# A change to a kernel

A Trainium2 kernel in raw Bass. Each change is traced through the code before it is run; then its result is given, and at the end why.

## The inputs

From the reference program:

~~~python
D_MODEL = 1024
BATCH = 1
SEQ = 512
DEPTH = 2
HEAD_DIM = 64
RET_HEADS = 8
DIL_HEADS = 8
SB_HEADS = D_MODEL // HEAD_DIM
RET_WIDTH = RET_HEADS * HEAD_DIM
DIL_WIDTH = DIL_HEADS * HEAD_DIM
SB_WIDTH = SB_HEADS * HEAD_DIM
HYB_IN = 4 * RET_WIDTH + 3 * DIL_WIDTH
D_FF = 2816
BLOCK = 128
RET_CHUNK = 128
RET_ROPE_THETA = 10000.0
ROPE_THETA = 500000.0
ROPE_DIM = HEAD_DIM // 4
DILATED_PATTERNS = ((128, 1), (512, 4), (2048, 16))
NORM_EPS = 1e-6
GN_EPS = 1e-5
N_EVEN = (DEPTH + 1) // 2
N_ODD = DEPTH // 2
MIX_WIDTH = D_MODEL
POOL_WIDTH = D_MODEL // 2
POOL_WINDOWS = (2, 4, 8, 16)
POOL_GROUPS = len(POOL_WINDOWS)
POOL_GC = POOL_WIDTH // POOL_GROUPS
NSA_HEADS = (MIX_WIDTH - POOL_WIDTH) // HEAD_DIM
KV_GROUPS = 2
HEADS_PER_GROUP = NSA_HEADS // KV_GROUPS
N_BRANCH = 3
CMP_LEN = 32
CMP_STRIDE = 16
SEL_LEN = 64
SEL_TOPN = 16
WINDOW = 512
Q_BLOCK = 128
D_FF_2 = 4 * D_MODEL
ROPE_THETA_2 = 10000.0
EPS = 1e-6
NEG = -1e30
FORCED_SCORE = 1e4
def setup_inputs(seed=0):
    out = dict(first_inputs(seed))
    for name, value in second_inputs(seed + 1).items():
        if name != "x":
            out[name + "_2"] = value
    return out
def setup_inputs(seed=0):
    import zlib
    import numpy as np
    out = dict(_drawn_inputs(seed))
    spreads = {}
    factors = {'ffn1_norm': 3.903,
     'ffn2_norm': 5.185,
     'ret_gn': 6.666,
     'final_norm': 2.67,
     'b_mod_2': 2.736,
     'norm1_2': 6.794,
     'q_norm_2': 8.0,
     'k_norm_2': 8.0}
    for name, (base, spread) in spreads.items():
        noise = np.random.default_rng([zlib.crc32(name.encode()), seed]).standard_normal(out[name].shape)
        drawn = base * np.exp(spread * noise) if base else spread * noise
        out[name] = __import__('jax').numpy.asarray(drawn.astype(out[name].dtype))
    for name, factor in factors.items():
        out[name] = (out[name] * factor).astype(out[name].dtype)
    return out
~~~

## The kernel

This version passes the check below. Parts that the changes do not touch are left out, as marked.

~~~python
from contextlib import ExitStack
import numpy as np
import concourse.bass as bass
from concourse import mybir
P = 128
SEQ = 512
D = 1024
KC = D // P
TB = SEQ // P
HD = 64
DEPTH = 2
D_FF = 2816
D_FF_2 = 4096
RET_W = 512
SLAB = 2048
FF_CHUNKS = D_FF // P
FF2_HALF = D_FF_2 // P // 2
N_CMP, CMP_LEN, CMP_STRIDE = 31, 32, 16
POOL_WINDOWS = (2, 4, 8, 16)
NEG = -1e30
EPS, GN_EPS = 1e-6, 1e-5
# ... lines 22 to 27 left out
CONST_COLS = {}
PARAM_COLS = {}
def layout(table, items):
    at = 0
    for name, width in items:
# ... lines 33 to 46 left out
class Cursor:
    def __init__(self):
        self.slab = 0
        self.proj = 0
# ... lines 51 to 61 left out
        self.rope = 0
# ... lines 63 to 68 left out
        self.attg = 0
        self.yt = 0
# ... lines 71 to 78 stand in the diff
        for i in range(lo, hi):
            step(i, i)
# ... lines 81 to 86 left out
def hybrid_stack_kernel(nc, A, out, stop=None):
    def slab_cols(w, c0, c1):
        return ("cols", w, c0, c1)
    phases = []
# ... lines 91 to 97 left out
    for l in range(L):
        ffn(3 * l, wslice("ffn1_w_in", l), wslice("ffn1_w_out", l))
        phases.append(("norm", 3 * l + 1, None))
        if l % 2 == 0:
            w = A["hyb_w_in"][0]
            def turn(*chunks, of):
                phases.append(("rope", [8 + i for i in chunks]) + of)
            of = ("rot", "cos", "sin")
            phases.append(("projT", w, [0, 256, 512], 8, None))
            turn(0, 1, of=of)
            phases.append(("projT", w, [768], 14, None))
            turn(2, 3, of=of)
            phases.append(("projT", w, [1536], 16, None))
            turn(4, 5, of=of)
# ... lines 112 to 129 stand in the diff
            w = A["sb_w_in"][0]
            for half in range(2):
                o = 512 * half
                phases.append(("projT", w, [o, o + 256, 1024 + o, 1280 + o], 8, HD ** -0.5))
                phases.append(("projV", w, [2048 + o, 2304 + o], 0))
# ... lines 135 to 161 left out
            phases.append(("outp", wslice("w_ff2_2", l), half * FF2_HALF, FF2_HALF // 2, ("mod", l, 5), "act"))
    if stop is not None:
# ... lines 164 to 170 stand in the diff
        place = [16512]
        def sb(name, shape, dt=F32, at=None):
            words = int(np.prod(shape[1:]))
            offset = place[0] if at is None else at
            t = nc.alloc_sbuf_tensor_at(name, shape, dt, offset=offset)
            if at is None:
# ... lines 177 to 182 left out
        w_hi = sb("w_hi", [P, 2, SLAB], F32R)
        w_lo = sb("w_lo", [P, 2, SLAB], F32R)
        h_hi = sb("h_hi", [P, KC, SEQ], F32R)
        h_lo = sb("h_lo", [P, KC, SEQ], F32R)
# ... lines 187 to 192 left out
        nbuf = sb("nbuf", [P, 2, SEQ])
# ... lines 194 to 201 left out
        gates = sb("gates", [P, TB, 24])
        small = sb("small", [P, 64])
        rcol = sb("rcol", [P, TB])
# ... lines 205 to 210 stand in the diff
        w2 = sb("w2", [P, 2, HD])
        hid = sb("hid", [P, 2, 32])
        k_cmp = sb("k_cmp", [P, 2, 32])
        v_cmp = sb("v_cmp", [P, 2, 4 * HD])
        p_cmp = nbuf[:, :, :].rearrange("p a t -> p (a t)").rearrange("p (i h n) -> p i h n", i=TB, h=8)
        assert place[0] <= 229368, place[0]
        ps = ctx.enter_context(nc.psum_tensor("ps", [P, 8, SEQ], F32))
        mod_rows = nc.dram_tensor("mod_rows", (DEPTH * 6, D), F32, kind="Internal").ap()
        def C(name, lo=0, n=None):
            at, width = CONST_COLS[name]
            return consts[:, at + lo:at + (width if n is None else lo + n)]
        def PR(name, i, n=1):
            at, _ = PARAM_COLS[name]
# ... lines 224 to 267 left out
        THREE = ((0, 0), (0, 1), (1, 0))
        def proj_piece_T(pe, e, bank, piece, inc, ks=range(KC), before=None, after=None):
# ... lines 270 to 281 left out
        def keep_warm(pe, bank, n=1):
            for _ in range(n):
                pe.matmul(ps[:, bank], h_hi[:, 0, 0:P], h_hi[:, 0], start=True, stop=True)
# ... lines 285 to 315 left out
        def pe_proj(pe, c, n, kind):
# ... lines 317 to 322 left out
            def step(j, e):
# ... lines 324 to 327 left out
                bank = 4 + 2 * ((q0 + e) % 2)
                if kind == "G":
                    wbuf, hbuf = (w_hi, w_lo), (h_hi, h_lo)
                    for k in range(KC):
                        for m, (a, b) in enumerate(THREE):
                            mm = pe.matmul(ps[0:24, bank], wbuf[a][:, (s0 + e) % 2, k * 256:k * 256 + 24], hbuf[b][:, k],
                                           start=(k == 0 and m == 0), stop=(k == KC - 1 and m == 2))
                    mm.then_inc(s["slab_used"], 1)
# ... lines 336 to 340 left out
                width = 256
                wbuf, hbuf = (w_hi, w_lo), (h_hi, h_lo)
                for t in range(TB):
                    o = ps[:, bank + t // 2, (t % 2) * 256:(t % 2) * 256 + width]
                    for k in range(KC):
                        for m, (a, b) in enumerate(THREE):
                            mm = pe.matmul(o, hbuf[b][:, k, t * P:(t + 1) * P],
                                           wbuf[a][:, (s0 + e) % 2, k * 256:k * 256 + width],
                                           start=(k == 0 and m == 0), stop=(k == KC - 1 and m == 2))
                mm.then_inc(s["slab_used"], 1)
# ... lines 351 to 353 left out
                    step(j, j)
                lo = 2 - q0
# ... lines 356 to 361 stand in the diff
            def products(e, half, d, first, final):
                for m, (a, b) in enumerate(THREE):
                    at = half * D + d * P
                    mm = pe.matmul(ps[:, d], wbuf[a][:, (s0 + e) % 2, at:at + P],
# ... lines 366 to 368 left out
            def begin(j):
                pe.wait_ge(s["w_lo_done"], j + (s0 + 1))
# ... lines 371 to 376 left out
            pe.wait_ge(s["evac_act"], c.proj - 1)
            pe.wait_ge(s["evac_dve"], c.proj - 1)
            for d in early:
                products(0, 0, d, True, False)
            pe.wait_ge(s["evac_act"], c.proj)
            pe.wait_ge(s["evac_dve"], c.proj)
            for d in (last_banks, last_banks + 1):
                products(0, 0, d, True, False)
            for d in range(KC):
                mm = products(0, 1, d, False, False)
            mm.then_inc(s["slab_used"], 1)
            def step(j, e):
                begin(j)
                for half in range(2):
                    for d in range(KC):
                        mm = products(e, half, d, False, False)
                mm.then_inc(s["slab_used"], 1)
            first_then_pairs(pe, 1, n - 1, step)
            begin(n - 1)
            for d in update_order(c):
                products(n - 1, 0, d, False, False)
                mm = products(n - 1, 1, d, False, True)
                mm.then_inc(s["slab_used" if d == update_order(c)[-1] else "bank_done"], 1)
# ... lines 400 to 403 left out
        def beside_proj(eng, c, n, last, step_work, split, a_split=None):
# ... lines 405 to 407 left out
            if a_split is None:
                run_steps(eng, c, n, last, step)
            else:
                first_then_pairs(eng, 0, n - 1, lambda j, e: step(j, e, True))
                a_split(eng, c, 0, 0, n)
                a_split(eng, c, 1, 1, n)
# ... lines 414 to 429 stand in the diff
                              ALU.subtract).then_inc(s["a_lo_done"], 1)
        def beside_outp(eng, c, n, last, split, a_split, begun):
            s0 = c.slab
# ... lines 433 to 436 left out
            def step(j, e, more, ahead):
                eng.wait_ge(s["slab_used"], j + (s0 + 1))
# ... lines 439 to 449 left out
        def pe_rope(pe, c, xs, rot):
            for i, (x, o) in enumerate(xs):
                n = c.rope + i
                if n >= 2:
                    pe.wait_ge(s["rope_sin"], n - 1)
                pe.matmul(o, C(rot), x, start=True, stop=True).then_inc(s["rope_rot"], 1)
            c.rope += len(xs)
# ... lines 457 to 463 stand in the diff
                eng.wait_ge(s["rope_cos"], n + 1)
                eng.wait_ge(s["rope_sin"], n + 1)
                eng.tensor_tensor(x, xc, xs_, ALU.add).then_inc(s["rope_done"], 1)
            c.rope += len(xs)
        def hn_width(x):
            return [(b, min(P, x.shape[-1] - b * P)) for b in range((x.shape[-1] + P - 1) // P)]
        def pe_hn_sum(pe, c, sqs, col):
            c.hnsq += len(sqs)
            pe.wait_ge(s["hn_sq"], c.hnsq)
            for j, x in enumerate(sqs):
                for b, m in hn_width(x):
                    at = col + 8 * j + 2 * b
                    mm = pe.matmul(ps[0:m, 3, at:at + 2], x[:, b * P:b * P + m], C("head_cols"), start=True, stop=True)
            mm.then_inc(s["hn_sum"], 1)
# ... lines 478 to 481 left out
        def dve_hn_factor(eng, c, m, w, col, upto=None, eps=EPS):
            c.hnb += 1
            ms, y, u = (hn_s[0:m, a, 0:w] for a in range(3))
            eng.wait_ge(s["hn_sum"], c.hnb if upto is None else upto)
            link(eng, eng.tensor_scalar(ms, ps[0:m, 3, col:col + w], eps, None, ALU.add), "hn_ms")
            eng.wait_ge(s["hn_rms"], c.hnb)
            link(eng, eng.reciprocal(y, y))
# ... lines 489 to 495 stand in the diff
                at = 8 * j + 2 * b
                mm = pe.matmul(o[:, b * P:b * P + m], r[0:m, at:at + 2].rearrange("p h d -> p (h d)"),
                               C("ident")[0:m, 0:m], start=True, stop=True)
            mm.then_inc(s["hn_bcast"], 1)
        def dve_hn_scale(eng, c, x, o, gain):
            c.hn += 1
            eng.wait_ge(s["hn_bcast"], c.hn)
            eng.scalar_tensor_tensor(x, x, gain, o, ALU.mult, ALU.mult).then_inc(s["hn_done"], 1)
        def att_jobs(spec):
            return [(g, h) for g in range(len(spec["groups"])) for h in range(8)]
        def qk_rows(h):
            return slice((h % 2) * HD, (h % 2) * HD + HD)
        def s_bank(a):
            return ps[:, (0, 1, 7)[a % 3]]
# ... lines 510 to 513 left out
        def pe_attention(pe, c, spec):
# ... lines 515 to 517 left out
            for g, (I, br, first, last) in enumerate(spec["groups"]):
                if last:
                    y_at[8 * g + 7 + 7] = I
            done = 0
            for i in range(n + 9):
                if i < n:
                    g, h = jobs[i]
                    I, br = spec["groups"][g][:2]
# ... lines 526 to 532 stand in the diff
                    I = spec["groups"][g][0]
                    a = c.att + i - 2
                    if a >= 2:
                        pe.wait_ge(s["att_pt"], a - 1)
                    keep_warm(pe, 2 + a % 2, 2)
# ... lines 538 to 542 left out
                if 3 <= i <= n + 2:
                    g, h = jobs[i - 3]
                    I, br = spec["groups"][g][:2]
# ... lines 546 to 549 left out
                    for b in range(I + 1):
                        mm = pe.matmul(ps[:, 4 + ag % 2, h * HD:(h + 1) * HD], scr[:, 4 + a % 2, b * P:(b + 1) * P],
                                       spec["v"](br, h, b), start=(b == 0), stop=(b == I))
                    mm.then_inc(s["att_o"], 1)
# ... lines 554 to 623 left out
        def dve_group(eng, c, spec, g):
# ... lines 625 to 631 left out
                link(eng, eng.tensor_tensor(rec, rec, spec["gate"](I, br), ALU.mult))
# ... lines 633 to 635 left out
            ins = eng.tensor_tensor(dst.rearrange("p (h d) -> p h d", h=8), o,
# ... lines 637 to 644 left out
        def link(eng, ins, also=None):
            name = "dve_chain" if eng is nc.vector or "Vector" in type(eng).__name__ else "act_chain"
            if also is not None:
                name = also
            links[name] = links.get(name, 0) + 1
            ins.then_inc(s[name], 1)
            eng.wait_ge(s[name], links[name])
        @block.sync
        def _(sp):
            c = Cursor()
            sp.dma_start(params[:, :], A["params"]).then_inc(s["in_loaded"], 16)
            def rows(w):
# ... lines 657 to 669 left out
            for pi, ph in enumerate(phases):
                if ph[0] == "proj":
                    kind, w, off = ph[2][0]
                    def fill(dst, j):
# ... lines 674 to 679 left out
                    load(len(ph[2]), fill)
                elif ph[0] == "outp":
                    w, c0, n = ph[1:4]
                    def fill(dst, j):
                        wr = w.rearrange("(k p) n -> k p n", p=P)
                        return [(dst[:, a * D:(a + 1) * D],
# ... lines 686 to 692 stand in the diff
                            return [(d3[:, a * 4:a * 4 + 4, :], rows(ph[1])[:, a * 4:a * 4 + 4, col:col + 256])
                                    for a in range(2)]
                        load(1, fill)
                elif ph[0] == "projG":
                    def fill(dst, j):
# ... lines 698 to 701 left out
                elif ph[0] == "rope" and not decays_asked:
                    decays_asked = True
                    sp.wait_ge(s["x_ready"], KC * sum(q[0] == "outp" for q in phases[:pi]))
                    sp.dma_start(scr[:, 0:8], A["decays"].rearrange("h p t -> p h t")).then_inc(s["dec_loaded"], 16)
                elif ph[0] == "nsa_pre" and ph[2] == 0:
                    l = ph[1]
                    before = phases[:pi]
                    sp.wait_ge(s["x_ready"], KC * sum(q[0] == "outp" or q[2:] == ("final",) for q in before))
                    for g in range(2):
                        rows_g = slice(g * HD, g * HD + HD)
                        sp.dma_start(scr[rows_g, 4:12].rearrange("p a t -> p (a t)").rearrange("p (b l o) -> p b l o", b=2, l=CMP_LEN),
                                     A["cmp_w1_2"][l].rearrange("b (l d) o -> d b l o", d=HD)).then_inc(s["cm_w"], 16)
                        sp.dma_start(w2[rows_g], A["cmp_w2_2"][l].rearrange("b d o -> d b o")).then_inc(s["cm_w"], 16)
                    sp.wait_ge(s["h_lo_done"], KC * sum(q[0] == "norm" and q[2] != "final" for q in before))
                    sp.dma_start(pool_w, A["pool_w_2"][l].rearrange("g c d -> c g d")).then_inc(s["cm_w"], 16)
            sp.wait_ge(s["x_ready"], KC * sum(ph[0] == "outp" or ph[2:] == ("final",) for ph in phases))
# ... lines 718 to 737 stand in the diff
            "v": lambda br, h, b: nsa_v[:, b, br * P + (h // 4) * HD:br * P + (h // 4) * HD + HD],
        }
# ... lines 740 to 745 stand in the diff
        sb_scr = scr[:, :, :].rearrange("p a t -> p (a t)")
        sb_at = {0: 0, 1: SEQ, 3: SEQ + 3 * P, 2: 2 * SEQ}
        def sb_packed(kind, h, J):
            at = (2 * kind + h % 2) * (2 * SEQ + 2 * P) + sb_at[J]
            return sb_scr[:, at:at + SEQ - J * P]
# ... lines 751 to 763 left out
        def windows(kv):
            return scr[:, 2 * kv:2 * kv + 2].rearrange("p a t -> p (a t)")[:, 0:CMP_LEN * N_CMP].rearrange(
# ... lines 766 to 783 stand in the diff
                    split(eng, c.slab + 2, c.slab)
                else:
                    c.late_split = lambda n=c.slab: split(eng, n + 2, n)
                if ph[0] == "projG":
                    if mine == 0:
                        eng.copy(gates_T, ps[0:24, bank]).then_inc(s[name], 1)
                    else:
                        eng.wait_ge(s[name], c.proj)
                        eng.sem_inc(s[name], 1)
# ... lines 793 to 803 stand in the diff
                    eng.wait_ge(s["rstd_done"], c.norm)
                    for b in range(TB):
                        dst, src = evac_projection(ph, i, bank, b // 2)
                        ins = eng.mul(dst[:, b % 2], src[:, b % 2], rcol[:, b:b + 1])
                    ins.then_inc(s[name], 1)
                else:
                    if c.proj:
                        eng.wait_ge(s[name], c.proj)
                    eng.sem_inc(s[name], 1)
                c.slab += 1
                c.proj += 1
        def wait_projections(eng, c):
            eng.wait_ge(s["evac_act"], c.proj)
            eng.wait_ge(s["evac_dve"], c.proj)
        @block.tensor
        def _(pe):
            c = Cursor()
            pe.wait_ge(s["in_loaded"], 32)
            for ph in phases:
# ... lines 823 to 846 left out
                elif ph[0] == "rope":
                    pe.wait_ge(s["evac_dve"], c.proj - 1)
                    pe_rope(pe, c, rope_xs(c, ph[1]), ph[2])
# ... lines 850 to 872 stand in the diff
                        pe.wait_ge(s["ret_copy"], 4)
                        for g in (0, 1):
                            pe.matmul(ps[:, g], C("bones"), act[:, g], start=True, stop=True).then_inc(s["ret_mean"], 1)
                    elif step == 1:
                        pe_hn_sum(pe, c, [nbuf[:, 0], nbuf[:, 1]], 0)
                        pe.wait_ge(s["ret_cen"], 2)
                        for g in (2, 3):
                            pe.matmul(ps[:, g - 2], C("bones"), act[:, g], start=True, stop=True).then_inc(s["ret_mean"], 1)
                    elif step == 2:
# ... lines 882 to 894 stand in the diff
                    pe_attention(pe, c, dil_spec)
                    pe.wait_ge(s["yt_y"], c.yt)
                elif ph[0] == "stick":
                    wait_projections(pe, c)
                    b0, h0 = c.sb, c.sbh
                    def sb_z(h, J):
# ... lines 901 to 903 left out
                        pe.matmul(sb_bank(b)[:, 0:SEQ - J * P], act[qk_rows(h), K0 + h // 2, J * P:(J + 1) * P],
                                  act[qk_rows(h), Q0 + h // 2, J * P:], start=True, stop=True).then_inc(s["sb_z"], 1)
                    def sb_a(h, J):
                        b = b0 + 4 * h + 3 - J
                        W = SEQ - J * P
# ... lines 909 to 911 left out
                        mm = pe.matmul(o[:, 0:W], C("neg_tri"), sp_of(J), start=False, stop=(J == 3),
                                       skip_group_check=True)
                        if J < 3:
                            if J < 2:
                                pe.wait_ge(s["sb_sum"], 2 * (h0 + h) + 2 - J)
                            mm = pe.matmul(o[:, P:W], C("neg_one"), sp_of(3) if J == 2 else sb_tail(J),
                                           start=False, stop=True, skip_group_check=True)
                        mm.then_inc(s["sb_a"], 1)
                    def sb_o(h):
                        pe.wait_ge(s["sb_cut"], b0 + 4 * h + 4)
                        pair = (h0 + h) // 2
                        if h % 2 == 0 and pair >= 2:
                            pe.wait_ge(s["sb_y"], pair - 1)
                        for J in range(TB):
                            mm = pe.matmul(ps[qk_rows(h), 4 + pair % 2, J * P:], head_v[:, J, h * HD:(h + 1) * HD],
# ... lines 927 to 1039 left out
        def _(eng):
# ... lines 1041 to 1046 left out
            for pi, ph in enumerate(phases):
                last = pi == last_slabs
                if ph[0] == "norm":
# ... lines 1050 to 1068 left out
                    if ph[2] not in (None, "final"):
                        for i, k in enumerate(c.order):
                            eng.wait_ge(s["h_full"], KC * (c.hnorms - 6) + i + 1)
                            at = ph[2][0] * 48 + ph[2][1] * KC + k
# ... lines 1073 to 1079 left out
                elif ph[0] == "proj":
                    def work(j, e, bank, split):
                        q = c.proj + e
                        eng.wait_ge(s["slab_used"], j + (c.slab + 1))
                        if split:
                            split()
                        if ph[1] == "swiglu":
                            eng.wait_ge(s["gate_normed"], j + (c.proj - c.relus + 1))
                            eng.activation(stage[:, q % 2, 0:SEQ], stage[:, q % 2, 0:SEQ], ACT.Silu
                                           ).then_inc(s["evac_act"], 1)
                        else:
                            eng.wait_ge(s["evac_dve"], j + (c.proj - 1))
                            eng.activation(stage[:, q % 2].rearrange("p (a t) -> p a t", a=2), ps[:, bank:bank + 2],
                                           ACT.Relu).then_inc(s["evac_act"], 1)
                    n = len(ph[2])
                    c.relus = c.proj - c.swiglus
                    beside_proj(eng, c, n, last, work, split_hi, a_split_hi)
# ... lines 1097 to 1102 stand in the diff
                    if c.pending_split and phases[pi + 1:] and phases[pi + 1][0] == "proj":
                        c.pending_split()
                        c.pending_split = None
                elif ph[0] in ("projT", "projV", "projG"):
# ... lines 1107 to 1112 stand in the diff
                        eng.activation(act[:, 16:20], act[:, 16:20], ACT.Silu).then_inc(s["ret_gate"], 1)
                    if step in (1, 2):
                        act_hn_root(eng, c, P, 16)
                    if step in (0, 1):
                        if step == 1:
                            eng.wait_ge(s["hn_sum"], 1)
                        for i in range(2):
                            g = 2 * step + i
                            eng.wait_ge(s["ret_cen"], g + 1)
                            eng.activation(nbuf[:, i], act[:, g], ACT.Square).then_inc(s["hn_sq"], 1)
# ... lines 1123 to 1128 left out
                elif ph[0] == "stick":
# ... lines 1130 to 1132 left out
                    def sb_abs(i):
                        b, W = b0 + i, SEQ - (3 - i % 4) * P
# ... lines 1135 to 1138 left out
                    def sb_exp(i):
                        b, W = b0 + i, SEQ - (3 - i % 4) * P
                        eng.wait_ge(s["sb_abs"], b + 1)
                        eng.activation(sb_u(b, W), sb_u(b, W), ACT.Exp, scale=-1.0).then_inc(s["sb_e"], 1)
                    def sb_ln(i):
                        b, W = b0 + i, SEQ - (3 - i % 4) * P
# ... lines 1145 to 1222 left out
        def _(eng):
# ... lines 1224 to 1226 left out
            for g in range(DEPTH * 6):
# ... lines 1228 to 1253 left out
                if part == 5:
# ... lines 1255 to 1259 left out
                    for half in range(2):
                        scale = mods[:, l * 48 + (3 * half + 1) * KC:l * 48 + (3 * half + 2) * KC]
                        eng.tensor_scalar(gmod[:, l, half], scale, 1.0, None, ALU.add).then_inc(s["gmod_one"], 1)
                        eng.wait_ge(s["gmod_one"], 2 * l + half + 1)
                        ins = eng.tensor_tensor(gmod[:, l, half], gmod[:, l, half],
                                                PR("norms", (7 + 2 * l + half) * KC, KC), ALU.mult)
# ... lines 1266 to 1268 left out
            n_sum = n_tail = 0
            for pi, ph in enumerate(phases):
# ... lines 1271 to 1277 stand in the diff
                    u = act[:, 8 + g]
                    cur, span = u, 1
                    for a in range(g + 1):
                        nxt = sums[a % 2]
                        eng.tensor_copy(nxt[:, 0:span], cur[:, 0:span]).then_inc(s["pl_sum"], 1)
# ... lines 1283 to 1290 left out
                    eng.tensor_scalar(mean[:, 16:], cur[:, 16:], 1.0 / win, None, ALU.mult).then_inc(s["pl_tail"], 1)
                    n_tail += 2
                    eng.wait_ge(s["pl_tail"], n_tail)
                    eng.tensor_tensor(u, mean, u, ALU.subtract).then_inc(s["pl_x"], 1)
                    eng.wait_ge(s["pl_x"], 4 * l + g + 1)
        @block.vector
        def _(eng):
# ... lines 1298 to 1301 left out
            for pi, ph in enumerate(phases):
                last = pi == last_slabs
# ... lines 1304 to 1368 left out
                elif ph[0] == "proj":
                    def work(j, e, bank, split):
                        q = c.proj + e
                        st = stage[:, q % 2]
                        if ph[1] == "swiglu":
                            eng.wait_ge(s["slab_used"], j + (c.slab + 1))
                            eng.tensor_tensor(st[:, 0:SEQ], ps[:, bank], rstd[:, :], ALU.mult).then_inc(s["gate_normed"], 1)
                            eng.tensor_tensor(st[:, SEQ:], ps[:, bank + 1], rstd[:, :], ALU.mult).then_inc(s["up_normed"], 1)
# ... lines 1377 to 1379 left out
                            eng.wait_ge(s["evac_act"], j + (c.proj + 1))
                            dst = act[:, bass.ds(j, 1), :].rearrange("p a t -> p (a t)")
                            eng.tensor_tensor(dst, st[:, 0:SEQ], st[:, SEQ:], ALU.mult).then_inc(s["evac_dve"], 1)
                        else:
                            if split:
                                split()
                            eng.wait_ge(s["evac_act"], j + (c.proj + 1))
                            dst = act[:, bass.ds(j * 2, 2), :]
                            st = st.rearrange("p (a t) -> p a t", a=2)
                            eng.tensor_tensor(dst, st, st, ALU.mult).then_inc(s["evac_dve"], 1)
# ... lines 1390 to 1393 left out
                    beside_proj(eng, c, n, last, work, split_lo, a_split_lo)
                    if ph[1] == "swiglu":
                        c.swiglus += n
# ... lines 1397 to 1402 stand in the diff
                    def update(i, ph=ph, order=c.order, base=base, slabs=c.slab):
                        d = order[i]
                        if ph[4][0] in ("half", "one"):
                            g = 0.5 if ph[4][0] == "half" else 1.0
                        else:
                            at = ph[4][1] * 48 + ph[4][2] * KC + d
# ... lines 1409 to 1411 left out
                        else:
                            eng.wait_ge(s["slab_used"], slabs)
# ... lines 1414 to 1426 left out
                elif ph[0] == "rope":
                    eng.wait_ge(s["evac_dve"], c.proj)
                    dve_rope(eng, c, rope_xs(c, ph[1]), ph[3], ph[4], rope_tmp)
                elif ph[0] == "retention":
                    wait_projections(eng, c)
                    eng.wait_ge(s["dec_loaded"], 16)
# ... lines 1433 to 1448 stand in the diff
                    step = ph[1]
# ... lines 1450 to 1452 left out
                    def scale(g, bank):
                        dve_hn_scale(eng, c, act[:, g], ps[:, bank], PR("ret_gn", g))
                        eng.wait_ge(s["hn_done"], c.hn)
                        eng.wait_ge(s["ret_gate"], 1)
                        eng.tensor_tensor(act[:, g], act[:, g], act[:, 16 + g], ALU.mult).then_inc(s["ret_y"], 1)
# ... lines 1458 to 1555 left out
                elif ph[0] == "nsa_pre":
                    l, step = ph[1:]
                    tmp = scr[:, 4:8]
                    if step == 0:
                        wait_projections(eng, c)
                        for kv in range(2):
                            src = act[:, 16 + 3 * kv].rearrange("p (n j) -> p j n", j=CMP_STRIDE)
                            for a in range(2):
                                pe_ = PR("pe", (2 * l + kv) * CMP_LEN + a * CMP_STRIDE, CMP_STRIDE)
                                ins = eng.tensor_tensor(windows(kv)[:, a * CMP_STRIDE:(a + 1) * CMP_STRIDE],
# ... lines 1566 to 1605 left out
        at, width = CONST_COLS[name]
# ... lines 1607 to 1700 left out
~~~

## The check

Each version is built for the chip and then run in the instruction-level simulator with its race detector on. The run must end, and the outputs must be finite and agree with the reference within bounds. A version can fail by a data race, a semaphore race, a deadlock, NaN or inf, wrong values, a read of memory that it has not written, or a refusal by the build. The simulator fills memory that was never written with NaN and refuses most reads of bytes that still belong to an earlier tile.

## Change 1, to the kernel above

~~~diff
--- before.py
+++ after.py
@@ -71,8 +71,7 @@
         self.sb = 0
         self.sbh = 0
         self.pool = 0
-        self.cmp = 0
-        self.cmpb = 0
+        self.second = 0
 def first_then_pairs(eng, lo, hi, step):
     pairs = (hi - lo) // 2
     if pairs < 2:
@@ -112,18 +111,14 @@
             phases.append(("projT", w, [1792], 18, None))
             turn(6, 7, of=of)
             phases.append(("projV", w, [1024, 1280], 0))
-            phases.append(("retention",))
-            of = ("rot_dil", "cos_dil", "sin_dil")
-            for i in range(3):
-                phases.append(("projT", w, [2048 + 256 * i], 8 + 2 * i, None))
-                phases.append(("group_norm", i))
-            phases.append(("projT", w, [2816], 14, None))
+            phases.append(("retention", w, [2048 + 256 * i for i in range(4)]))
+            phases.append(("group_norm", 0))
+            phases.append(("projV", w, [3072], 0))
+            phases.append(("group_norm", 1))
+            phases.append(("projV", w, [3328], 1))
+            phases.append(("group_norm", 2))
             phases.append(("group_norm", 3))
-            turn(0, 1, of=of)
-            phases.append(("projV", w, [3072], 0))
-            turn(2, 3, 4, of=of)
-            phases.append(("projV", w, [3328], 1))
-            turn(5, 6, 7, of=of)
+            turn(3, 7, of=("rot_dil", "cos_dil", "sin_dil"))
             phases.append(("dilated",))
             phases.append(("outp", A["hyb_w_out"][0], 0, KC // 2, ("one",), "mix"))
         else:
@@ -164,7 +159,7 @@
         phases = phases[:stop]
     def slabs_of(ph):
         return {"proj": lambda: len(ph[2]), "outp": lambda: ph[3], "projT": lambda: len(ph[2]),
-                "projV": lambda: len(ph[2]), "projG": lambda: 1}.get(ph[0], lambda: 0)()
+                "projV": lambda: len(ph[2]), "projG": lambda: 1, "retention": lambda: len(ph[2])}.get(ph[0], lambda: 0)()
     N_SLABS = sum(slabs_of(ph) for ph in phases)
     last_slabs = max(i for i, ph in enumerate(phases) if slabs_of(ph))
     with ExitStack() as ctx:
@@ -205,6 +200,7 @@
         scr = sb("scr", [P, 12, SEQ], F32, at=scr_at)
         hn_s = sb("hn_s", [P, 3, 16])
         hn_r = act[:, 4:6].rearrange("p a t -> p (a t)").rearrange("p (w d) -> p w d", d=HD)
+        gn_r = scr[:, 0:2].rearrange("p a t -> p (a t)").rearrange("p (w d) -> p w d", d=HD)
         hn_rk = act[:, 6].rearrange("p (w d) -> p w d", d=HD)
         cm_s = sb("cm_s", [P, 2, 32])
         pool_w = rstd[:, :].rearrange("p (g d) -> p g d", g=4)
@@ -356,6 +352,27 @@
             first_then_pairs(pe, lo, n, step)
             c.slab += n
             c.proj += n
+        def dense_T(pe, c, n):
+            for _ in range(n):
+                pe.wait_ge(s["w_lo_done"], c.slab + 1)
+                pe.wait_ge(s["evac_act"], c.proj - 1)
+                pe.wait_ge(s["evac_dve"], c.proj - 1)
+                bank = 4 + 2 * (c.proj % 2)
+                wbuf, hbuf = (w_hi, w_lo), (h_hi, h_lo)
+                for piece in range(2):
+                    for k in range(KC):
+                        at = k * 256 + piece * P
+                        for m, (a, b) in enumerate(THREE):
+                            mm = pe.matmul(ps[:, bank + piece], wbuf[a][:, c.slab % 2, at:at + P], hbuf[b][:, k],
+                                           start=(k == 0 and m == 0), stop=(k == KC - 1 and m == 2))
+                            if piece == 1 and k == KC - 1 and m == 2:
+                                mm.then_inc(s["slab_used"], 1)
+                                c.slab += 1
+                                c.proj += 1
+                            yield
+        def advance(fill, n):
+            for _ in range(n):
+                next(fill, None)
         def pe_outp(pe, c, n):
             s0, r0 = c.slab, c.outp
             wbuf, abuf = (w_hi, w_lo), (a_hi, a_lo)
@@ -414,16 +431,21 @@
                 step(n - 1, n - 1, not last)
             c.slab += n
             c.proj += n
+        def a_chunks(c, j):
+            if not isinstance(j, int):
+                return act[:, bass.ds(j * 2, 2), :]
+            at = 2 * j + (c.second if j >= 2 else 0)
+            return act[:, at:at + 2, :]
         def a_split_hi(eng, c, j, e, ahead=0):
             if not isinstance(j, int) or j >= 2:
                 eng.wait_ge(s["slab_used"], j + (c.slab - 1))
-            src = act[:, bass.ds(j * 2, 2), :] if not isinstance(j, int) else act[:, 2 * j:2 * j + 2, :]
+            src = a_chunks(c, j)
             if ahead:
                 eng.wait_ge(s["evac_dve"], c.proj + 4)
             eng.copy(a_hi[:, (c.outp + e) % 2].rearrange("p (a t) -> p a t", a=2), src).then_inc(s["a_hi_done"], 1)
         def a_split_lo(eng, c, j, e, ahead=0):
             eng.wait_ge(s["a_hi_done"], j + (c.outp + 1))
-            src = act[:, bass.ds(j * 2, 2), :] if not isinstance(j, int) else act[:, 2 * j:2 * j + 2, :]
+            src = a_chunks(c, j)
             r = (c.outp + e) % 2
             eng.tensor_tensor(a_lo[:, r].rearrange("p (a t) -> p a t", a=2), src,
                               a_hi[:, r].bitcast(F32).rearrange("p (a t) -> p a t", a=2),
@@ -457,7 +479,10 @@
         def dve_rope(eng, c, xs, cos, sin, tmp):
             for i, (x, o) in enumerate(xs):
                 n, width = c.rope + i, x.shape[-1]
-                xc, xs_ = tmp[:, n % 2, 0:width], tmp[:, 2 + n % 2, 0:width]
+                deep = tmp.shape[1] == 4
+                xc, xs_ = tmp[:, n % 2 if deep else 0, 0:width], tmp[:, 2 + n % 2 if deep else 1, 0:width]
+                if n and not deep:
+                    eng.wait_ge(s["rope_done"], n)
                 eng.tensor_tensor(xc, x, C(cos, 0, width), ALU.mult).then_inc(s["rope_cos"], 1)
                 eng.wait_ge(s["rope_rot"], n + 1)
                 eng.tensor_tensor(xs_, o, C(sin, 0, width), ALU.mult).then_inc(s["rope_sin"], 1)
@@ -489,7 +514,8 @@
             link(eng, eng.tensor_tensor(u, ms, y, ALU.mult))
             link(eng, eng.tensor_tensor(u, u, y, ALU.mult))
             link(eng, eng.tensor_scalar(u, u, -0.5, 1.5, ALU.mult, ALU.add))
-            link(eng, eng.tensor_tensor((hn_r if m == P else hn_rk)[0:m, 0:w], y.unsqueeze(2).to_broadcast([m, w, HD]),
+            r = gn_r if eps == GN_EPS else hn_r if m == P else hn_rk
+            link(eng, eng.tensor_tensor(r[0:m, 0:w], y.unsqueeze(2).to_broadcast([m, w, HD]),
                                         u.unsqueeze(2).to_broadcast([m, w, HD]), ALU.mult), "hn_chain")
         def pe_hn_bcast(pe, c, x, o, r, j):
             for b, m in hn_width(x):
@@ -526,7 +552,7 @@
                     a = c.att + i
                     if a >= 3:
                         pe.wait_ge(s["att_max"], a - 2)
-                    pe.matmul(s_bank(a)[:, 0:(I + 1) * P], act[qk_rows(h), spec["q"] + h // 2, I * P:(I + 1) * P],
+                    pe.matmul(s_bank(a)[:, 0:(I + 1) * P], spec["q"](h)[:, I * P:(I + 1) * P],
                               spec["k"](br, h)[:, 0:(I + 1) * P], start=True, stop=True).then_inc(s["att_s"], 1)
                 if 2 <= i <= n + 1:
                     g, h = jobs[i - 2]
@@ -686,7 +712,7 @@
                                  wr[bass.ds(j * 2 + (c0 + a), 1), :, :].rearrange("k p n -> p (k n)"))
                                 for a in range(2)]
                     load(n, fill)
-                elif ph[0] in ("projT", "projV"):
+                elif ph[0] in ("projT", "projV", "retention"):
                     for col in ph[2]:
                         def fill(dst, j):
                             d3 = dst.rearrange("p (k n) -> p k n", n=256)
@@ -718,20 +744,23 @@
             sp.dma_start(out, xT[:, :, :]).then_inc(s["stored"], 16)
             sp.wait_ge(s["stored"], 16)
         Q0, K0 = 8, 12
+        DIL_AT = (8, 12, 9, 13, 10, 14, 11, 15)
         ret_v = act[:, 4:8]
         head_v = act[:, 16:20]
         nsa_v = act[:, 20:22].rearrange("p a t -> p (a t)").rearrange("p (b n) -> p b n", b=TB)
         dil_spec = {
-            "groups": [(I, 0, True, True) for I in range(TB)], "q": Q0, "y": 4, "mask": "mask_dil", "gate": None,
+            "groups": [(I, 0, True, True) for I in range(TB)], "y": 16, "mask": "mask_dil", "gate": None,
             "spare": act[:, 20],
-            "k": lambda br, h: act[qk_rows(h), K0 + h // 2],
-            "v": lambda br, h, b: head_v[:, b, h * HD:(h + 1) * HD],
+            "q": lambda h: act[qk_rows(h), DIL_AT[h // 2]],
+            "k": lambda br, h: act[qk_rows(h), DIL_AT[4 + h // 2]],
+            "v": lambda br, h, b: ret_v[:, b, h * HD:(h + 1) * HD],
         }
         def nsa_k(br, h):
             straight = h % 2 == h // 4
             return act[qk_rows(h), (17 + br) if straight else (16 + 3 * br)]
         nsa_spec = {
-            "groups": [(I, br, False, br == 1) for I in range(TB) for br in range(2)], "q": 12, "y": 4,
+            "groups": [(I, br, False, br == 1) for I in range(TB) for br in range(2)], "y": 4,
+            "q": lambda h: act[qk_rows(h), 12 + h // 2],
             "mask": "mask_causal", "spare": act[:, 3],
             "gate": lambda I, br: gates[:, I].rearrange("p (h b) -> p h b", b=3)[:, :, br + 1],
             "k": nsa_k,
@@ -740,6 +769,9 @@
         gates_T = act[0:24, 7]
         def rope_xs(c, chunks):
             return [(act[:, ch], ps[:, (c.rope + i) % 2]) for i, ch in enumerate(chunks)]
+        def slab_rope(c, j):
+            bank = 4 + 2 * ((c.proj - 1) % 2)
+            return [(act[:, 8 + j + 4 * a], ps[:, bank + a]) for a in range(2)]
         def cmp_values(g):
             return ps[0:N_CMP, 2, 128:128 + HD] if g == 0 else ps[0:N_CMP, 3, 64:64 + HD]
         rope_tmp = scr[:, 8:12]
@@ -766,18 +798,20 @@
                 "p (l n) -> p l n", n=N_CMP)
         def evac_projection(ph, i, bank, mine):
             src = ps[:, bank + mine]
+            if ph[0] == "retention":
+                return act[:, 8 + i + 4 * mine], src
             if ph[0] == "projT":
                 return act[:, ph[3] + 2 * i + mine], src
             src = src.rearrange("p (a n) -> p a n", a=2)
             two = slice(2 * mine, 2 * mine + 2)
             if ph[2][0] == 1536:
                 return nsa_v[:, two], src
-            v = ret_v if ph[2][0] == 1024 else head_v
+            v = ret_v if ph[2][0] in (1024, 3072, 3328) else head_v
             i += ph[3]
             return v[:, two, 256 * i:256 * i + 256], src
         STEPS = ("rope", "group_norm", "nsa_pre")
-        def beside_projection(eng, c, ph, last, split, mine, name, next_ph=None):
-            for i in range(len(ph[2])):
+        def beside_projection(eng, c, ph, last, split, mine, name, next_ph=None, only=None):
+            for i in range(len(ph[2])) if only is None else [only]:
                 eng.wait_ge(s["slab_used"], c.slab + 1)
                 bank = 4 + 2 * (c.proj % 2)
                 if mine == 0 or i < len(ph[2]) - 1 or next_ph not in STEPS:
@@ -793,11 +827,11 @@
                 elif not c.deferred:
                     dst, src = evac_projection(ph, i, bank, mine)
                     (eng.copy if mine == 0 else eng.tensor_copy)(dst, src).then_inc(s[name], 1)
-                elif ph[0] == "projT" and mine == 1:
+                elif ph[0] in ("projT", "retention") and mine == 1:
                     eng.wait_ge(s["rstd_done"], c.norm)
                     for piece in range(2):
                         dst, src = evac_projection(ph, i, bank, piece)
-                        scale = ph[4] if ph[4] is not None and i < 2 else 1.0
+                        scale = ph[4] if ph[0] == "projT" and ph[4] is not None and i < 2 else 1.0
                         ins = eng.scalar_tensor_tensor(dst, src, scale, rstd[:, :], ALU.mult, ALU.mult)
                     ins.then_inc(s[name], 1)
                 elif ph[0] == "projV" and mine == 0:
@@ -850,23 +884,32 @@
                 elif ph[0] == "retention":
                     wait_projections(pe, c)
                     pe.wait_ge(s["rope_done"], c.rope)
-                    for i in range(33):
-                        if i < 32:
-                            h, J = i // 4, i % 4
-                            if i >= 2:
-                                pe.wait_ge(s["ret_p"], i - 1)
-                            keep_warm(pe, 2 + i % 2, 1)
-                            pe.matmul(ps[:, 2 + i % 2, 0:SEQ - J * P], act[qk_rows(h), K0 + h // 2, J * P:(J + 1) * P],
-                                      act[qk_rows(h), Q0 + h // 2, J * P:], start=True, stop=True
-                                      ).then_inc(s["ret_s"], 1)
+                    fill = dense_T(pe, c, len(ph[2]))
+                    for i in range(17):
+                        if i < 16:
+                            pair, J = i // 4, i % 4
+                            for o in range(2):
+                                if i:
+                                    pe.wait_ge(s["ret_p"], 2 * i - 1 + o)
+                                rows = qk_rows(o)
+                                pe.matmul(ps[:, 2 + o, 0:SEQ - J * P], act[rows, K0 + pair, J * P:(J + 1) * P],
+                                          act[rows, Q0 + pair, J * P:], start=True, stop=True).then_inc(s["ret_s"], 1)
+                            if J == 3 and pair:
+                                pe.wait_ge(s["rope_sin"], c.rope)
+                            advance(fill, 12)
+                            if J == 2 and pair:
+                                pe.wait_ge(s["evac_dve"], c.proj)
+                                pe_rope(pe, c, slab_rope(c, pair - 1), "rot_dil")
                         if i:
-                            h, J = (i - 1) // 4, (i - 1) % 4
-                            pe.wait_ge(s["ret_p"], i)
-                            if J == 0 and h % 2 == 0 and h >= 4:
-                                pe.wait_ge(s["ret_copy"], h // 2 - 1)
-                            pe.matmul(ps[qk_rows(h), (h // 2) % 2, J * P:], ret_v[:, J, h * HD:(h + 1) * HD],
-                                      scr[:, 8 + (i - 1) % 2, 0:SEQ - J * P], start=(J == 0), stop=(J == 3)
-                                      ).then_inc(s["ret_o"], 1)
+                            pair, J = (i - 1) // 4, (i - 1) % 4
+                            if J == 0 and pair >= 2:
+                                pe.wait_ge(s["ret_copy"], pair - 1)
+                            for o in range(2):
+                                h = 2 * pair + o
+                                pe.wait_ge(s["ret_p"], 2 * i - 1 + o)
+                                pe.matmul(ps[qk_rows(o), pair % 2, J * P:], ret_v[:, J, h * HD:(h + 1) * HD],
+                                          scr[:, 8 + 2 * ((i - 1) % 2) + o, 0:SEQ - J * P], start=(J == 0), stop=(J == 3)
+                                          ).then_inc(s["ret_o"], 1)
                 elif ph[0] == "group_norm":
                     step = ph[1]
                     if step == 0:
@@ -882,13 +925,13 @@
                         pe.wait_ge(s["ret_cen"], 4)
                         pe.wait_ge(s["hn_chain"], 1)
                         for g in (0, 1):
-                            pe_hn_bcast(pe, c, act[:, g], ps[:, g], hn_r, g)
+                            pe_hn_bcast(pe, c, act[:, g], ps[:, g], gn_r, g)
                         pe_hn_sum(pe, c, [nbuf[:, 0], nbuf[:, 1]], 0)
                     elif step == 3:
                         pe.wait_ge(s["hn_chain"], 2)
                         pe.wait_ge(s["hn_done"], 2)
                         for g in (0, 1):
-                            pe_hn_bcast(pe, c, act[:, 2 + g], ps[:, 2 + g], hn_r, g)
+                            pe_hn_bcast(pe, c, act[:, 2 + g], ps[:, 2 + g], gn_r, g)
                 elif ph[0] == "dilated":
                     wait_projections(pe, c)
                     pe.wait_ge(s["rope_done"], c.rope)
@@ -1097,6 +1140,7 @@
                     if ph[1] == "swiglu":
                         c.swiglus += n
                 elif ph[0] == "outp":
+                    c.second = 12 if phases[pi - 1][0] == "dilated" else 0
                     beside_outp(eng, c, ph[3], last, split_hi, a_split_hi, ph[5] == "act")
                     c.order = update_order(c)
                     c.outs += 1
@@ -1107,6 +1151,8 @@
                     beside_projection(eng, c, ph, last, split_hi, 0, "evac_act")
                 elif ph[0] == "retention":
                     wait_projections(eng, c)
+                    for j in range(4):
+                        beside_projection(eng, c, ph, last, split_hi, 0, "evac_act", None, j)
                 elif ph[0] == "group_norm":
                     step = ph[1]
                     if step == 2:
@@ -1271,7 +1317,7 @@
                 if ph[0] != "nsa":
                     continue
                 l = ph[1]
-                n_proj = sum(slabs_of(q) for q in phases[:pi] if q[0] in ("proj", "projT", "projV", "projG")) - 1
+                n_proj = sum(slabs_of(q) for q in phases[:pi] if q[0] in ("proj", "projT", "projV", "projG", "retention")) - 1
                 eng.wait_ge(s["evac_act"], n_proj)
                 eng.wait_ge(s["evac_dve"], n_proj)
                 for g, win in enumerate(POOL_WINDOWS):
@@ -1397,6 +1443,7 @@
                 elif ph[0] == "outp":
                     if ph[4][0] == "mod":
                         eng.wait_ge(s["gmod_done"], ph[4][1] + 1)
+                    c.second = 12 if phases[pi - 1][0] == "dilated" else 0
                     beside_outp(eng, c, ph[3], last, split_lo, a_split_lo, ph[5] == "act")
                     c.order = update_order(c)
                     base = (KC - 1) * sum(q[0] == "outp" for q in phases[:pi])
@@ -1433,16 +1480,23 @@
                     def gn_copy(g):
                         eng.wait_ge(s["ret_o"], 8 * (g + 1))
                         eng.tensor_copy(act[:, g], ps[:, g % 2]).then_inc(s["ret_copy"], 1)
-                    for i in range(32):
-                        h, J = i // 4, i % 4
+                    for i in range(16):
+                        pair, J = i // 4, i % 4
                         W = SEQ - J * P
-                        eng.wait_ge(s["ret_s"], i + 1)
-                        if i >= 2:
-                            eng.wait_ge(s["ret_o"], i - 1)
-                        eng.tensor_tensor(scr[:, 8 + i % 2, 0:W], ps[:, 2 + i % 2, 0:W], scr[:, h, 0:W], ALU.mult
-                                          ).then_inc(s["ret_p"], 1)
-                        if i >= 9 and i % 8 == 1:
-                            gn_copy(i // 8 - 1)
+                        for o in range(2):
+                            eng.wait_ge(s["ret_s"], 2 * i + 1 + o)
+                            if i >= 2:
+                                eng.wait_ge(s["ret_o"], 2 * (i - 2) + 1 + o)
+                            eng.tensor_tensor(scr[:, 8 + 2 * (i % 2) + o, 0:W], ps[:, 2 + o, 0:W],
+                                              scr[:, 2 * pair + o, 0:W], ALU.mult).then_inc(s["ret_p"], 1)
+                        if J == 0 and pair:
+                            beside_projection(eng, c, ph, last, split_lo, 1, "evac_dve", None, pair - 1)
+                        if J == 1 and pair:
+                            gn_copy(pair - 1)
+                        if J == 2 and pair:
+                            eng.wait_ge(s["evac_dve"], c.proj)
+                            dve_rope(eng, c, slab_rope(c, pair - 1), "cos_dil", "sin_dil", nbuf)
+                    beside_projection(eng, c, ph, last, split_lo, 1, "evac_dve", None, 3)
                     gn_copy(3)
                     eng.wait_ge(s["ret_copy"], 4)
                 elif ph[0] == "group_norm":
~~~

### Trace

**Step 1. Inventory, in diff order.**
- Cursor: `cmp` and `cmpb` go, `second` comes.
- Phases: `retention` carries four slabs (2048+256i). Both value slabs sit between group_norm steps, and only `turn(3, 7)` remains as a dilated rope phase.
- `slabs_of`, the sync load and the pool `n_proj` list learn `retention`.
- `gn_r` is `scr[:, 0:2]`, used when eps is GN_EPS.
- `dense_T`/`advance`: projection matmuls are interleaved, in banks 4..7.
- `a_chunks`: chunks j>=2 shift by `c.second`.
- `dve_rope` accepts a 2-row tmp (`nbuf`).
- Specs: `q` becomes a function, `DIL_AT` is added, dilated y moves to act 16 and V to `ret_v`.
- `evac_projection` and `beside_projection` gain retention and `only`.
- PE and DVE retention loops work on head pairs, banks 2+o, with `scr` 8..11 as products.
- group_norm broadcasts read `gn_r`.

**Step 2. Does the filler end where the loop expects?** One slab yields 2*8*3 = 48 matmuls. `advance(fill, 12)` runs at i=0..15, 192 in total, which is four slabs. Slab p starts at i=4p and ends at i=4p+3. The cursors are bumped before the last yield, so matmul 192 leaves c.slab and c.proj at +4. Nothing is left undone.

**Step 3. Score and product handshakes.** Scores i, head o overwrite bank 2+o, read by product 2(i-1)+o. The wait is `ret_p` >= 2i-1+o: at i=1 it is 1, 2; at i=15 it is 29, 30. That is exact. The product buffer 8+2(i%2)+o was read by output matmul 2(i-2)+o, and DVE waits `ret_o` >= 2(i-2)+1+o, also exact. At i=16 PE waits for 31, 32. The decay row is `scr[:, 2 * pair + o]`, which is head h. Outputs of the two heads share bank pair%2 but occupy partitions 0-63 and 64-127. The Trainium skill's PSUM page makes the cleared region bank x quadrant, so the two groups stay independent. The K=64 score matmuls of the two row halves write separate banks, 2 and 3.

**Step 4. Bank pair%2 reuse.** At pair 2, J=0, PE waits `ret_copy` >= 1. DVE's `gn_copy(0)` runs at i=5 after `ret_o` >= 8. Pair 3 waits for 2, supplied at i=9. `gn_copy(3)` waits for 32, reached at PE i=16.

**Step 5. Can projection evacuation overwrite live q/k?** Slab pair-1 goes to act[8+pair-1] and act[12+pair-1], exactly the retention q and k of pair-1. DVE does this at i=4*pair, after both `ret_s` waits of that trip, and PE matmuls complete in order, so pair-1's scores are finished. Slab 3 goes after the loop, after `ret_s` >= 32. If ACT were to copy, `slab_used` comes after the i=4j+3 scores in PE order.

**Step 6. Filler banks and weights.** Slab p needs `w_lo_done` c.slab+1. Slabs 0 and 1 are split beside the preceding `projV`, whose next phase `retention` is not in `STEPS`, so no late split arises. Slab 2 is split beside slab 0 at DVE i=4, before PE needs it at i=8; slab 3 at DVE i=8, before PE i=12. The evacuation wait c.proj-1 covers the slab two back. Does a rope result still live in that bank? Slab 0's rope runs at i=6 in slab 0's bank; at i=7 PE waits `rope_sin` >= c.rope, and slab 2 starts at i=8. The same holds at i=11. The last comes at i=15, before the value slab reuses slab 2's bank.

**Step 7. Rope indices and a possible cycle.** At PE i=6, c.proj is base+1, since slab 1 is unfinished, so `slab_rope` takes slab 0's bank. DVE's c.proj is also base+1 after one `beside_projection`. Both name act 8 and 12. The PE wait `evac_dve` >= base+1 is met at DVE i=4, which needs `slab_used` of PE i=3 and the scores of PE i=4. DVE's rope then waits `rope_rot` from PE i=6. PE i=7 waits for products of i=6, which DVE issues before that rope. The two `pe_rope` waits need `rope_sin` 7 and 8, already there from the first eight ropes. No cycle appears. The waits on `evac_dve` alone rely on deferred evacuation, where DVE handles both pieces; the retained rope phase shows the same single wait, and the setting of `c.deferred` is in omitted lines.

**Step 8. nbuf as rope scratch.** Each trip waits `rope_done` >= n before writing `xc`, so the earlier add has read both rows. `rope_cos`, `rope_rot` and `rope_sin` order the rest. ACT later writes squares into nbuf after `ret_cen`, which DVE issues after its ropes; the next DVE work waits on PE results. The old norm readers of nbuf precede `rstd_done`.

**Step 9. Chunk map.** Slabs 0..3 land at (8,12), (9,13), (10,14), (11,15). `DIL_AT` lists q as 8,12,9,13 and k as 10,14,11,15, which agrees. `turn(3, 7)` ropes act 11 and 15, giving 14+2 = 16 ropes. It follows two more slabs, so `evac_dve` >= c.proj-1 covers slab 3. Its banks 0 and 1 were read by the scales of g=0,1, and PE step 3 has waited `hn_done` >= 2.

**Step 10. Values and gn_r.** Columns 3072 and 3328 go to `ret_v` halves 0 and 1 through `i += ph[3]`. ACT writes them after that slab's `slab_used`, behind all retention output matmuls. The old `hn_r` (act 4:6) would collide; `gn_r` lies over decays that DVE has finished reading. Its 16x64 view fits index 8j+2b up to 15. Its second write follows scales that waited `hn_bcast`; PE step 3 waits `hn_chain` >= 2.

**Step 11. Is a step phase without a preceding slab a danger for `late_split`?** group_norm 0 now has none pending. The call, in omitted lines, likely tolerates absence. On DVE the first value slab defers its split to group_norm 1, the second to the end of the rope phase. Slab 5 is split beside slab 3 immediately, because `next_ph` is None.

**Step 12. Dilated result and outp.** y lies at act 16..19. The gates there are last read by the `ret_y` multiplies before dilated work on DVE. `a_chunks` gives 2j+12 = 16 and 18 for j=2, 3. That shift needs integer j; with n=4 the loop bounds are in omitted lines, and a range of at most three stays in Python. `c.second` is set before `beside_outp` on both engines and reset at each later outp. Remaining uses of `c.cmp` would lie in omitted lines too.

**Step 13. Weighing.** No printed line yields a fault. The riskiest new access is the rope write into a projection bank beside the filler; `pe.wait_ge(s["rope_sin"], c.rope)` at J==3 closes it. The residual risk is in the omitted outp loop, the removed fields and the transposed y path. The forecast is a pass.

Verdict before the run: it passes the check (chance of passing: 82 in 100).

### Result

The version passed the check. It also gave the right result on a Trainium2 chip.

## Why change 1 passed

A near version failed with a data race:

~~~text
RaceCondition: Single-core race (core 0)
WRITE(act_55) without proper synchronization with prior op READ(act_55) which is Pool instruction #357, but this WRITE is only synchronized with Pool instructions through #178.
Prior Instruction I-16075 :  PL TensorCopy wait:S[pl_x]>=1 out=[dt.float32@m_in_61_set:[[2048, 128], [1, 1]]] in=[dt.float32@act_55_set+4608:[[11264, 128], [1, 1]]]  update:S[pl_sum]++1
Current Instruction I-18470 : DVE TensorCopy wait:S[slab_used]>=172 out=[dt.float32@act_55_set+4608:[[11264, 128], [1, 512]]] in=[dt.float32@ps_set+3584:[[4096, 128], [1, 512]]]  update:S[evac_dve]++1
~~~

From that version to this one:

~~~diff
--- before.py
+++ after.py
@@ -1318,5 +1318,5 @@
                     continue
                 l = ph[1]
-                n_proj = sum(slabs_of(q) for q in phases[:pi] if q[0] in ("proj", "projT", "projV", "projG")) - 1
+                n_proj = sum(slabs_of(q) for q in phases[:pi] if q[0] in ("proj", "projT", "projV", "projG", "retention")) - 1
                 eng.wait_ge(s["evac_act"], n_proj)
                 eng.wait_ge(s["evac_dve"], n_proj)
~~~

The change moves four slabs out of `projT` phases into `("retention", w, [2048 + 256 * i for i in range(4)])`. They still raise `evac_act` and `evac_dve` through `beside_projection`. The Pool stream does not follow those phases. At each `nsa` phase it waits for an absolute `n_proj`, summed from a list of phase names. The previous kernel was protected because all four slabs were `projT` and the list held that name. Now `"retention"` in the list, with its entry in `slabs_of`, keeps the sum unchanged.

The near version lacks only that name, so both waits are four too low and Pool may start four evacuations early. Its message shows this. Pool TensorCopy I-16075 reads act at offset 4608, which is chunk 4608/512 = 9, the `u = act[:, 8 + g]` of g = 1. DVE TensorCopy I-18470 writes all 512 columns of that chunk from PSUM offset 3584 (bank 7) and then raises `evac_dve`. It is likely the very evacuation Pool should have waited for; the message does not say which phase it belongs to.

The deciding rule comes from the code: a fixed semaphore target must count every phase that increments it up to the evacuation being waited for. The skill's overview adds that engines run in parallel and synchronise only through semaphores. The message confirms the missing order.

The trace in hindsight. The forecast was right. No single step decided it: steps 2 to 10 close the interleaving, and their counts (48 and 192 matmuls, waits 1, 2, 29, 30, 31, 32, ropes 14 + 2 = 16) recount correctly. The most fragile line was only listed, in step 1: "the pool `n_proj` list learn `retention`". No later step computed that sum or asked which Pool reads it orders, and step 13 ranked another access as riskiest. Steps 7, 8, 11 and 12 rested partly on left-out lines: the setting of `c.deferred`, the earlier readers of nbuf, the late split, the outp loop and other uses of `c.cmp`. The pass settles these for this build in the simulator, and the correct chip run adds agreement of the output.

To carry over. When work moves into a phase of another name, find every engine whose wait target is summed from phase names, and recompute that target against the increments the moved work still makes.
